# A change to a kernel

A Trainium2 kernel in Tile. Each change is traced through the code before it is run; then its result is given, and at the end why.

## The inputs

From the reference program:

~~~python
D_MODEL = 1024
BATCH = 1
SEQ = 256
DEPTH = 2
N_MEM = 256
EPS = 1e-6
A_WIDTH = D_MODEL // 2
A_CONV = 3
B_HEADS = 8
B_HEAD_DIM = D_MODEL // (2 * B_HEADS)
DILATED_PATTERN = ((128, 1), (512, 4), (2048, 16))
C_HEADS = 8
C_HEAD_DIM = D_MODEL // C_HEADS
C_CONV = 4
C_CHUNK = 64
X_HEADS = 4
X_HEAD_DIM = 64
D_FF = 2816
N_EXPERTS = 8
TOP_K = 2
D_FF_EXPERT = D_FF // 2
N_EVEN = (DEPTH + 1) // 2
N_ODD = DEPTH // 2
N_META = 16
BLOCK = 128
D_INNER = 2 * D_MODEL
SSD_HEAD_DIM = 64
SSD_HEADS = D_INNER // SSD_HEAD_DIM
SSD_GROUPS = 8
SSD_HEADS_PER_GROUP = SSD_HEADS // SSD_GROUPS
SSD_STATE = 128
CONV_WIDTH = 4
CONV_DIM = D_INNER + 2 * SSD_GROUPS * SSD_STATE
ATTN_HEAD_DIM = 64
ATTN_Q_HEADS = D_MODEL // ATTN_HEAD_DIM
ATTN_KV_HEADS = ATTN_Q_HEADS // 4
ATTN_REP = ATTN_Q_HEADS // ATTN_KV_HEADS
D_ATTN = ATTN_Q_HEADS * ATTN_HEAD_DIM
D_KV = ATTN_KV_HEADS * ATTN_HEAD_DIM
WINDOW = 128
ROPE_THETA = 10000.0
N_BRANCH = 2
D_FF_2 = 4 * D_MODEL
def setup_inputs(seed=0):
    out = dict(first_inputs(seed))
    for name, value in second_inputs(seed + 1).items():
        if name != "x":
            out[name + "_2"] = value
    return out
def setup_inputs(seed=0):
    import zlib
    import numpy as np
    out = dict(_drawn_inputs(seed))
    spreads = {}
    factors = {'norm_xattn': 8.0,
     'ev_k_norm': 2.894,
     'xa_q_norm': 2.935,
     'norm1_g_2': 3.955,
     'b_gate_2': 8.0,
     'conv_b_2': 8.0,
     'd_skip_2': 64.0,
     'ssd_norm_g_2': 5.996,
     'q_norm_g_2': 8.0,
     'k_norm_g_2': 8.0,
     'sinks_2': 26.243,
     'norm2_g_2': 2.953}
    for name, (base, spread) in spreads.items():
        noise = np.random.default_rng([zlib.crc32(name.encode()), seed]).standard_normal(out[name].shape)
        drawn = base * np.exp(spread * noise) if base else spread * noise
        out[name] = jnp.asarray(drawn.astype(out[name].dtype))
    for name, factor in factors.items():
        out[name] = (out[name] * factor).astype(out[name].dtype)
    return out
~~~

## The kernel

This version passes the check below. Parts that the changes do not touch are left out, as marked.

~~~python
import numpy as np
import concourse.bass as bass
from concourse import mybir
F32 = mybir.dt.float32
F32R = mybir.dt.float32r
AF = mybir.ActivationFunctionType
ALU = mybir.AluOpType
AX = mybir.AxisListType
P = 128
D = 1024
T1 = 256
META = 16
T2 = 272
EPS = 1e-6
BIG = 1e30
WCOLS = 2048
COMMON = {
    "acc": (T2, 1), "sq": (T2, 2), "hn": (T2, 2), "rb": (T2, 1), "hsq": (T2, 2), "cv": (T2, 2), "sth": (T2, 2),
    "W": (512, 2), "rsv": (72, 3), "rtok": (4, 2), "hst": (24, 4), "den": (16, 2), "am": (16, 6), "gain2": (1, 4),
    "xt": (2 * T2, 24),
}
RINGS_A = {
    "xe": (2 * T2, 4), "tA": (T2, 3), "tB": (T2, 3), "tC": (T2, 3), "yv": (T2, 2), "L": (T2, 12), "KV": (2 * T2, 5), "xk": (2 * T2, 2),
    "oa": (P, 2),
}
RINGS_B = {
    "yv": (T2, 2), "L": (T1, 16), "lv": (7 * P, 1), "B": (512, 12), "vp": (T1, 4), "on": (T1, 4), "vn": (T1, 4),
    "S": (P, 4), "kd": (P, 4), "oa": (P, 4), "jk": (P, 1),
# ... lines 29 to 35 stand in the diff
    "xe": (2 * T2, 8), "tA": (T2, 2), "tB": (T2, 2), "tC": (256, 1), "yv": (256, 2), "L": (T2, 15), "KV": (2 * T2, 3),
    "mask": (432, 1), "vb": (256, 1), "E": (1024, 2), "q0": (P, 2), "dt": (96, 6), "ac": (384, 1),
# ... lines 38 to 43 stand in the diff
BV = [(0, 72), (72, 72), (144, 128)]
def _tiles(w, cols, c):
    k = w.shape[0]
    w = w[:, cols]
# ... lines 48 to 92 left out
    p.add("iota", np.tile(i[None, :], (P, 1)))
    e = np.arange(8)
    p.add("before", np.tile((e[None, :] < e[:, None]).reshape(1, 64), (P, 1)))
# ... lines 96 to 104 left out
    p.rope = np.concatenate([cos.T[i % 32], sin.T[i % 32] * sign[:, None].astype(np.float32)], axis=1)
# ... lines 106 to 108 left out
    add = np.where(ok, 0.0, -BIG).astype(np.float32)
# ... lines 110 to 194 left out
class Net:
    def __init__(self, tc, A, soff, coff, ctx, first):
        self.tc, self.nc, self.A = tc, tc.nc, A
# ... lines 198 to 207 left out
        self.uid, self.loads, self.rings = 0, 0, {}
# ... lines 209 to 214 left out
        self.first = self.load(first, 8)
# ... lines 216 to 222 left out
        for tag, (words, bufs) in rings.items():
            self.rings[tag] = (pool, words, bufs)
    def C(self, name):
        o, n = self.coff[name]
        return self.cst[:, o:o + n]
# ... lines 228 to 230 left out
    def wt(self, shape, tag):
        pool, words, bufs = self.rings[tag]
        self.uid += 1
        t = pool.tile([P, words], F32, name=f"{tag}_{self.uid}", tag=tag, bufs=bufs)
        n = int(np.prod(shape[1:]))
        v = t[:shape[0], :n]
        if len(shape) == 3:
            v = v.rearrange("p (a b) -> p a b", b=shape[2])
        elif len(shape) == 4:
            v = v.rearrange("p (a b c) -> p a b c", b=shape[2], c=shape[3])
        return v
    def xt(self, tag="xt"):
        pool, words, bufs = self.rings[tag]
        self.uid += 1
        return pool.tile([P, 2, T2], F32R, name=f"{tag}_{self.uid}", tag=tag, bufs=bufs)
# ... lines 246 to 251 left out
    def load(self, ap, kt):
# ... lines 253 to 255 left out
        out = []
        step = kt if n <= WCOLS // 2 else (kt + 1) // 2
# ... lines 258 to 264 stand in the diff
            self.nc.sync.dma_start(raw, ap[:, k0 * c:k0 * c + m])
            out.append((m // c, c, raw))
        return out
    def weights(self, ap, kt):
        nc = self.nc
        out = []
        for t, c, raw in ap if isinstance(ap, list) else self.load(ap, kt):
            self.uid += 1
            hi = self.whi.tile([P, WCOLS // 2], F32R, name=f"whi_{self.uid}", tag="whi")
            lo = self.wlo.tile([P, WCOLS // 2], F32R, name=f"wlo_{self.uid}", tag="wlo")
# ... lines 275 to 278 left out
    def mm3(self, out, wh, wl, x, t0, t1, start, stop):
        mm = self.nc.tensor.matmul
# ... lines 281 to 287 stand in the diff
            wk = self.weights(ap, kt)
            cols = [(s, min(P, wk[0][0].shape[1] - s)) for s in range(0, wk[0][0].shape[1], P)]
            for group in [cols] if fresh else [[c] for c in cols]:
                ps = [self.mm()[:w, :t1 - t0] for s, w in group]
                for k, (wh, wl) in enumerate(wk):
                    for p, (s, w) in zip(ps, group):
                        self.mm3(p, wh[:, s:s + w], wl[:, s:s + w], X[k], t0, t1, k == 0, k == kt - 1)
# ... lines 295 to 300 stand in the diff
        kt = len(X)
        for j, ap in enumerate(aps):
            wk = self.weights(ap, kt)
            c = wk[0][0].shape[1]
            for b, (o, n) in enumerate(blocks):
# ... lines 306 to 311 left out
                evac(j, b, ps)
    def split(self, dst, src, scale=None):
        nc = self.nc
        if scale is None:
            nc.scalar.activation(dst[:, 0], src, AF.Copy)
            nc.vector.tensor_tensor(out=dst[:, 1], in0=src, in1=dst[:, 0], op=ALU.subtract)
        else:
            nc.scalar.activation(dst[:, 0], src, AF.Copy, scale=scale)
            nc.vector.scalar_tensor_tensor(out=dst[:, 1], in0=src, scalar=scale, in1=dst[:, 0],
                                           op0=ALU.mult, op1=ALU.subtract)
    def rsqrt(self, out, in_, scale, n, eps=EPS):
        nc = self.nc
        V = nc.vector
        t = self.wt([P, 3, n], "rsv")
        v, a, y = (t[:, i, :] for i in range(3))
        V.tensor_scalar(out=v, in0=in_, scalar1=scale, scalar2=eps, op0=ALU.mult, op1=ALU.add)
# ... lines 328 to 331 left out
        V.tensor_scalar(out=y.bitcast(I32), in0=v.bitcast(I32), scalar1=1, scalar2=None, op0=ALU.logical_shift_right)
        V.tensor_scalar(out=y.bitcast(I32), in0=y.bitcast(I32), scalar1=-1.0, scalar2=float(0x5f3759df),
                        op0=ALU.mult, op1=ALU.add)
# ... lines 335 to 338 left out
    def rms(self, src, gain, T, blocks, pre, both=None, rb=None):
        nc = self.nc
        X = [self.xt() for _ in range(8)]
# ... lines 342 to 365 left out
        cols = blocks + (both or [])
# ... lines 367 to 388 left out
    def head_stats(self, sqs, blocks, scale, row=None):
        nc = self.nc
        nh, nb = 2 * len(sqs), len(blocks)
        ps = self.sm()
# ... lines 393 to 401 left out
        V = nc.vector
        p3 = ps[:, :nb * nh].rearrange("p (b h) -> p b h", b=nb)
        bc = row[:, :nb].unsqueeze(2).to_broadcast((P, nb, nh))
        V.tensor_tensor(out=r3, in0=p3, in1=bc, op=ALU.mult)
        V.tensor_tensor(out=r3, in0=r3, in1=bc, op=ALU.mult)
        self.rsqrt(r, r, scale, nb * nh)
        V.tensor_tensor(out=r3, in0=r3, in1=bc, op=ALU.mult)
# ... lines 409 to 411 left out
        ps = self.sm()
# ... lines 413 to 431 left out
    def hv(self, t0=META):
        return [self.h[:, k, t0:] for k in range(8)]
    def residual(self, t0=META):
        def evac(m, ps):
# ... lines 436 to 440 left out
    def even_mixer(self):
        nc, A = self.nc, self.A
        X, rb, r = self.rms(self.hv(), self.S("norm_mix0"), T1, B1, pre=False)
# ... lines 444 to 454 left out
        self.first = None
# ... lines 456 to 461 left out
        cnt, add = (self.wt([P, 2, 256], "KV") for _ in range(2))
# ... lines 463 to 467 left out
        V = [self.wt([P, 512], "KV") for _ in range(2)]
# ... lines 469 to 471 left out
        Y = [self.xt() for _ in range(8)]
        for b in range(2):
# ... lines 474 to 476 left out
            for h in range(8):
# ... lines 478 to 487 left out
                pr = self.wt([P, T2], "tB")[:, :n]
# ... lines 489 to 510 left out
        st = {}
# ... lines 512 to 532 left out
    def cross_kv(self, l):
        nc, A = self.nc, self.A
# ... lines 535 to 539 left out
        X, _, _ = self.rms(mem, self.S(f"norm_mem{l}"), T1, B1, pre=True)
# ... lines 541 to 561 left out
    def cross(self, l, kv):
        nc, A = self.nc, self.A
        k, v = kv
        X, _, r = self.rms(self.hv(), self.S(f"norm_xattn{l}"), T1, B1, pre=None)
        q = [self.xt() for _ in range(2)]
        sqs = []
        def qev(m, ps):
# ... lines 569 to 575 left out
        Y = [self.xt() for _ in range(2)]
        for b in range(2):
            for j in range(2):
                o = self.wt([P, P], "oa")
                first = None
                for u in range(2):
# ... lines 582 to 592 left out
                    pr = self.wt([P, T2], "tB")[:, :T1]
                    nc.scalar.activation(pr, ps, AF.Exp, scale=rq[:, b, h:h + 1], bias=m[:, 1:2], accum_out=m[:, 2:3])
                    tp = self.sm()
                    first = tp if first is None else first
# ... lines 597 to 609 left out
    def swiglu(self):
        nc, A = self.nc, self.A
        X, rb, _ = self.rms(self.hv(), self.S("norm_ffn0"), T1, B1, pre=False)
        st = {}
# ... lines 614 to 635 left out
        V = nc.vector
        t = self.wt([P, 4, n], "W")
        a, s, s2, p = (t[:, i, :] for i in range(4))
        V.scalar_tensor_tensor(out=a, in0=x, scalar=-1.0, in1=x, op0=ALU.mult, op1=ALU.max)
        nc.scalar.activation(s, a, AF.Exp, scale=-1.0)
        V.tensor_scalar(out=a, in0=s, scalar1=2.0, scalar2=None, op0=ALU.add)
        V.reciprocal(a, a)
        V.tensor_tensor(out=s, in0=s, in1=a, op=ALU.mult)
        V.tensor_tensor(out=s2, in0=s, in1=s, op=ALU.mult)
        V.tensor_scalar(out=p, in0=s2, scalar1=1.0 / 17, scalar2=None, op0=ALU.mult)
        for c in (15, 13, 11, 9, 7, 5, 3):
            V.scalar_tensor_tensor(out=p, in0=p, scalar=1.0 / c, in1=s2, op0=ALU.add, op1=ALU.mult)
        V.scalar_tensor_tensor(out=p, in0=p, scalar=1.0, in1=s, op0=ALU.add, op1=ALU.mult)
        V.tensor_scalar(out=a, in0=x, scalar1=0.0, scalar2=None, op0=ALU.max)
        V.scalar_tensor_tensor(out=out, in0=p, scalar=2.0, in1=a, op0=ALU.mult, op1=ALU.add)
    def conv(self, ps, w, n, bias=None):
# ... lines 652 to 664 left out
        nc.scalar.activation(th, x, AF.Tanh, scale=0.5)
        nc.vector.scalar_tensor_tensor(out=out, in0=th, scalar=1.0, in1=x, op0=ALU.add, op1=ALU.mult)
    def delta_mixer(self):
        nc, A = self.nc, self.A
        V, G, mm = nc.vector, nc.gpsimd, nc.tensor.matmul
        rb = self.wt([P, T2], "rb")[:, :T1]
        Xu, X, r = self.rms(self.hv(), self.S("norm_mix1"), T1, B1, pre=False, both=[], rb=rb)
        gates = [None] * 8
        def gate(m, ps):
# ... lines 674 to 690 left out
        V.tensor_scalar(out=beta, in0=beta, scalar1=0.5, scalar2=0.5, op0=ALU.mult, op1=ALU.add)
        V.tensor_tensor(out=tmp, in0=tp[:, :, 8:16], in1=self.S("oddtb").unsqueeze(1).to_broadcast((P, 2, 8)), op=ALU.add)
# ... lines 693 to 695 left out
        V.scalar_tensor_tensor(out=g, in0=g, scalar=-1.0, in1=ea.unsqueeze(1).to_broadcast((P, 2, 8)),
                               op0=ALU.mult, op1=ALU.mult)
# ... lines 698 to 702 left out
        V.tensor_scalar(out=sc[:, 3, :], in0=cs[:, 0:16], scalar1=-1.0, scalar2=None, op0=ALU.mult)
        nc.scalar.activation(sc[:, 4, :], sc[:, 2, :], AF.Exp)
        V.tensor_scalar(out=sc[:, 5, :], in0=sc[:, 4, :], scalar1=-1.0, scalar2=None, op0=ALU.mult)
        V.tensor_tensor(out=dl[:, 0, :], in0=cs[:, 16:24], in1=gc[:, 0, :], op=ALU.subtract)
        nc.scalar.activation(dl[:, 0, :], dl[:, 0, :], AF.Exp)
        og = self.wt([P, 1], "dog")
        V.tensor_scalar(out=og, in0=self.S("odog"), scalar1=0.5, scalar2=None, op0=ALU.mult)
# ... lines 710 to 713 left out
        Y = [self.xt() for _ in range(8)]
        st, heads = {}, {}
        blk = lambda b: slice(b * P, b * P + P)
        def pair(i):
            T = [[st[(2 * i + u, n)] for n in range(3)] for u in range(2)]
            hs = slice(2 * i, 2 * i + 2)
            ub = lambda t: t.rearrange("p (u b) -> p u b", u=2)
            hb = lambda t: t[:, :, hs].rearrange("p b u -> p u b")
# ... lines 722 to 743 left out
            E, x = (self.wt([P, 4, P], "B") for _ in range(2))
# ... lines 745 to 797 left out
            two = [slice(2 * u, 2 * u + 2) for u in range(2)]
            return [(2 * i + u, T[u], x[:, t, :], at[:, t, :], c[:, t], vs[:, t], kds[:, u:u + 1], rq2[:, t])
                    for u, t in enumerate(two)]
        def head(h, T, X, at, c, vs, kds, rq2):
# ... lines 802 to 825 left out
            oa = self.wt([P, P], "oa")
# ... lines 827 to 845 left out
        def finish(h):
            to = self.sm()[:, :256]
            for b in range(2):
                self.transpose(to[:, blk(b)], heads[h][:, b, :])
            yv = self.wt([P, T1], "yv")
            V.scalar_tensor_tensor(out=yv, in0=to, scalar=og, in1=gates[h], op0=ALU.mult, op1=ALU.mult)
            self.split(Y[h][:, :, :T1], yv)
# ... lines 853 to 858 left out
        for i in range(4):
            self.linear([A["od_in"][j] for j in range(3 * i, 3 * i + 3)], X, 0, T1, inev, m0=6 * i)
            steps = pair(i)
# ... lines 862 to 871 left out
        for _ in range(5):
# ... lines 873 to 879 left out
        for ps in acc:
# ... lines 881 to 891 left out
    def route(self):
        nc, A = self.nc, self.A
        V = nc.vector
        X, _, rtok = self.rms(self.hv(), self.S("norm_ffn1"), T1, B1, pre=None)
# ... lines 896 to 901 left out
        V.tensor_tensor(out=lg, in0=tp.rearrange("p (b e) -> p b e", b=2),
                        in1=rtok[:, :2].unsqueeze(2).to_broadcast((P, 2, 8)), op=ALU.mult)
        U = [[self.xt("xe") for _ in range(4)] for _ in range(2)]
        for b in range(2):
            for j in range(4):
                tp = self.sm()
                for part in range(2):
                    for i in range(2):
                        self.transpose(tp[:, part * 256 + i * P:part * 256 + i * P + P],
                                       X[2 * j + i][:, part, b * P:b * P + P].bitcast(F32))
                self.copy(b + j, U[b][j][:, :, :256], tp.rearrange("p (a c) -> p a c", a=2))
        rank = self.wt([P, 2, 8], "rt")
        four = (P, 2, 8, 8)
        mine, other = lg.unsqueeze(3).to_broadcast(four), lg.unsqueeze(2).to_broadcast(four)
        before = self.C("before").rearrange("p (a b) -> p a b", a=8).unsqueeze(1).to_broadcast(four)
        gt, eq = (self.wt([P, 2, 8, 8], "rt2") for _ in range(2))
        V.tensor_tensor(out=eq, in0=other, in1=mine, op=ALU.is_equal)
        V.tensor_tensor(out=gt, in0=other, in1=mine, op=ALU.is_gt)
        V.tensor_tensor(out=eq, in0=eq, in1=before, op=ALU.mult)
        V.tensor_tensor(out=gt, in0=gt, in1=eq, op=ALU.add)
        V.tensor_reduce(out=rank, in_=gt, op=ALU.add, axis=AX.X)
        o1, o2, mk, cb, t = (self.wt([P, 2, 8], "rt") for _ in range(5))
        V.tensor_scalar(out=o1, in0=rank, scalar1=0.0, scalar2=None, op0=ALU.is_equal)
        V.tensor_scalar(out=o2, in0=rank, scalar1=1.0, scalar2=None, op0=ALU.is_equal)
        V.tensor_tensor(out=mk, in0=o1, in1=o2, op=ALU.add)
        ps = self.sm()[:, :24]
        mm = nc.tensor.matmul
        mm(ps[:, 0:8], self.C("strict"), mk[:, 0, :], start=True, stop=True)
        mm(ps[:, 8:16], self.C("strict"), mk[:, 1, :], start=True, stop=False)
# ... lines 931 to 933 left out
        pos = self.wt([P, 2, 8], "rt")
        V.scalar_tensor_tensor(out=pos, in0=ps[:, 0:16].rearrange("p (b e) -> p b e", b=2), scalar=1.0, in1=mk,
                               op0=ALU.add, op1=ALU.mult)
        V.tensor_scalar(out=pos, in0=pos, scalar1=-1.0, scalar2=None, op0=ALU.add)
        G = self.places(pos)
        v = self.wt([P, 3, 2], "rt")
        V.tensor_reduce(out=v[:, 0, :], in_=lg, op=ALU.max, axis=AX.X)
        V.tensor_tensor(out=t, in0=o2, in1=lg, op=ALU.mult)
        V.tensor_reduce(out=v[:, 1, :], in_=t, op=ALU.add, axis=AX.X)
        V.tensor_tensor(out=v[:, 1, :], in0=v[:, 1, :], in1=v[:, 0, :], op=ALU.subtract)
        nc.scalar.activation(v[:, 1, :], v[:, 1, :], AF.Exp)
        V.tensor_scalar(out=v[:, 2, :], in0=v[:, 1, :], scalar1=1.0, scalar2=None, op0=ALU.add)
        V.reciprocal(v[:, 2, :], v[:, 2, :])
        V.tensor_tensor(out=v[:, 1, :], in0=v[:, 1, :], in1=v[:, 2, :], op=ALU.mult)
# ... lines 948 to 952 left out
        V.tensor_reduce(out=most, in_=ps[:, 16:24], op=ALU.max, axis=AX.X)
        self.most = self.const.tile([P, 1], mybir.dt.int32, name="most")
        V.tensor_copy(self.most, most)
        rc = self.wt([P, 2, 8, 2], "rt")
        for b in range(2):
            V.tensor_copy(rc[:, b, :, 0], rtok[:, b:b + 1].to_broadcast((P, 8)))
        V.tensor_copy(rc[:, :, :, 1], cb)
        return U, pos, rc, G
    def places(self, pos):
# ... lines 962 to 980 stand in the diff
                    for b in range(2):
                        mm(ps[:, part * 256:part * 256 + 256], U[b][k // 2][:, part, (k % 2) * P:(k % 2) * P + P],
                           cols[b].rearrange("p e s -> p (e s)"), start=b == 0, stop=b == 1)
                self.copy(k if pr == 0 else 0, xg[k][:, :, :256], ps.rearrange("p (a c) -> p a c", a=2))
            gT = self.wt([P, 2, T1], "KV").bitcast(F32R)
            tp = self.sm()
            for i in range(2):
                for b in range(2):
                    self.transpose(tp[:, i * 256 + b * P:i * 256 + b * P + P], cols[b][:, i, :].bitcast(F32))
            nc.scalar.activation(gT, tp.rearrange("p (a c) -> p a c", a=2), AF.Copy)
            ys = []
            for i in range(2):
                e = 2 * pr + i
                ps = self.sm()[:, :2]
                for b in range(2):
                    mm(ps, cols[b][:, i, :].bitcast(F32), rc[:, b, e, :], start=b == 0, stop=b == 1)
# ... lines 997 to 1003 left out
                def hidden(n, gate, up):
                    t, a = self.wt([P, n], "sth"), self.wt([P, n], "cv")
# ... lines 1006 to 1018 stand in the diff
                    for k, (wh, wl) in enumerate(wk):
                        xh, xl = (xg[k][:, q, i * P:i * P + P] for q in range(2))
# ... lines 1021 to 1034 stand in the diff
                        for n in range(2):
                            s = slice(512 * n, 512 * n + 512)
# ... lines 1037 to 1039 left out
                y = [self.xt() for _ in range(4)]
                for c in range(4):
                    self.split(y[c][:, :, :256], po[c // 2][:, (c % 2) * 256:(c % 2) * 256 + 256], scale=cs)
                ys.append(y)
            for m in range(8):
                ps = self.mm()[:, :T1]
                for i in range(2):
                    for part in range(2):
                        mm(ps, ys[i][m // 2][:, part, (m % 2) * P:(m % 2) * P + P], gT[:, i, :],
                           start=i + part == 0, stop=i + part == 2)
                self.residual()(m, ps)
    def rope(self, t, out):
        nc = self.nc
        ps = self.sm()[:, :T2]
        nc.tensor.matmul(ps, self.C("swap"), t, start=True, stop=True)
        a = self.wt([P, T2], "tB")
        nc.vector.tensor_tensor(out=a, in0=ps, in1=self.ropes[:, 1, :], op=ALU.mult)
        nc.gpsimd.tensor_tensor(out=t, in0=t, in1=self.ropes[:, 0, :], op=ALU.mult)
        nc.vector.tensor_tensor(out=out, in0=t, in1=a, op=ALU.add)
    def second_start(self):
        nc, A = self.nc, self.A
        self.ropes = self.wt([P, 2, T2], "KV")
        nc.sync.dma_start(self.ropes.rearrange("p a b -> p (a b)"), A["rope"])
# ... lines 1063 to 1067 left out
        for t, s, c in ((self.identr, self.ident, 1.0), (self.upaddr, self.C("upadd"), 1.0),
                        (self.onesr, self.ones[:64, :16], 1.0), (self.hsel, self.C("hsel")[:64], 1.0),
                        (self.nsel, self.C("hsel")[:64], -1.0)):
            nc.scalar.activation(t, s, AF.Copy, scale=c)
    def attention(self, l, Xu, X, r, t0, Y):
        nc, A = self.nc, self.A
        V, mm = nc.vector, nc.tensor.matmul
        kt = self.wt([P, 2, T2], "KV")
        sqs, raw = [], []
        def kev(m, ps):
            t = self.wt([P, T2], "tA")
            nc.scalar.activation(t, ps, AF.Copy)
            raw.append(t)
            s = self.wt([P, T2], "hsq")
            nc.scalar.activation(s, ps, AF.Square)
            sqs.append(s)
        self.linear([self.first if self.first else A[f"k{l}"][0]], Xu, 0, T2, kev, fresh=True)
        self.first = None
        rk = self.head_stats(sqs, B2, 1.0 / 64, r)
        for j in range(2):
            bc = self.head_bcast(rk, j, B2)
            V.scalar_tensor_tensor(out=raw[j], in0=raw[j], scalar=self.S(f"kg{l}"), in1=bc, op0=ALU.mult, op1=ALU.mult)
            self.rope(raw[j], kt[:, j, :])
        va, vb = self.wt([72, 2, 256], "KV"), self.wt([P, 256], "vb")
        vt = [va[:, 0, :], va[:, 1, :], vb]
        vcol = [r[:72, 0:1], r[:72, 3:4], r[:, 2:3]]
        def vev(j, b, ps):
            if b:
                V.tensor_scalar(out=vt[b], in0=ps, scalar1=vcol[b], scalar2=None, op0=ALU.mult)
            else:
                nc.scalar.activation(vt[b], ps, AF.Copy, scale=vcol[b])
        self.linear_tok([A[f"v{l}"][0]], Xu, BV, vev)
        nsink = self.wt([P, 16], "ms")
        V.tensor_scalar(out=nsink, in0=self.S(f"sink{l}"), scalar1=-1.0, scalar2=None, op0=ALU.mult)
        yield
        def qev(m, ps):
            t = self.wt([P, T2], "tA")
            nc.scalar.activation(t, ps, AF.Copy, scale=self.S(f"qg{l}"))
# ... lines 1106 to 1124 stand in the diff
                n = 144 if b == 1 else T2
                msk = self.amask[:, 0:144] if b == 1 else self.amask[:, 144:144 + T2]
                q0 = B2[b][0]
                for j in range(4):
                    den, mx, es = (self.wt([P, 2], "am") for _ in range(3))
                    o = self.wt([P, P], "oa")
                    first = None
                    for u in range(2):
# ... lines 1133 to 1136 left out
                        V.tensor_tensor_reduce(out=s, in0=ps, in1=msk, scale=rqs[i // 4][:, b, i % 4:i % 4 + 1],
                                               scalar=nsink[:, 8 * jp + i:8 * jp + i + 1], op0=ALU.add, op1=ALU.min,
                                               accum_out=mx[:, u:u + 1])
                        nc.scalar.activation(s, s, AF.Exp, scale=-1.0, bias=mx[:, u:u + 1], accum_out=den[:, u:u + 1])
                        tp = self.sm()
                        first = tp if first is None else first
# ... lines 1143 to 1155 left out
                        nc.scalar.activation(es[:, u:u + 1], es[:, u:u + 1], AF.Exp)
                        V.tensor_tensor(out=den[:, u:u + 1], in0=den[:, u:u + 1], in1=es[:, u:u + 1], op=ALU.add)
# ... lines 1158 to 1183 stand in the diff
        bc = lambda t: t.unsqueeze(2).to_broadcast((META, 8, META))
        ps = [self.sm()[:META, :64] for _ in range(2)]
# ... lines 1186 to 1196 left out
        V.tensor_tensor(out=s, in0=s, in1=am, op=ALU.subtract)
        mx, den, es = (self.wt([META, 8], "ms") for _ in range(3))
        sink = self.S(f"sink{l}")[:META, 8 * jp:8 * jp + 8]
        V.tensor_reduce(out=mx, in_=s, op=ALU.min, axis=AX.X)
        V.scalar_tensor_tensor(out=mx, in0=sink, scalar=-1.0, in1=mx, op0=ALU.mult, op1=ALU.min)
        V.tensor_tensor(out=s, in0=s, in1=bc(mx), op=ALU.subtract)
        nc.scalar.activation(s, s, AF.Exp, scale=-1.0)
        V.tensor_reduce(out=den, in_=s, op=ALU.add, axis=AX.X)
        V.tensor_tensor(out=es, in0=mx, in1=sink, op=ALU.add)
        nc.scalar.activation(es, es, AF.Exp)
        V.tensor_tensor(out=den, in0=den, in1=es, op=ALU.add)
        V.reciprocal(den, den)
        V.tensor_tensor(out=s, in0=s, in1=bc(den), op=ALU.mult)
# ... lines 1210 to 1225 left out
    def ssd_start(self, l, X, t0):
        nc, A = self.nc, self.A
        V, mm = nc.vector, nc.tensor.matmul
# ... lines 1229 to 1231 left out
        for b, (o, _) in enumerate(B2):
# ... lines 1233 to 1237 left out
        V.tensor_tensor(out=ac, in0=tp.rearrange("p (b h) -> p b h", b=3), in1=bc3(self.S(f"dtb{l}")), op=ALU.add)
        self.softplus(flat(dt), flat(ac), 96)
        nc.scalar.activation(cd[:, 0, :], self.S(f"alog{l}"), AF.Exp)
        V.scalar_tensor_tensor(out=adt, in0=dt, scalar=-1.0, in1=bc3(cd[:, 0, :]), op0=ALU.mult, op1=ALU.mult)
# ... lines 1242 to 1259 left out
        pos = self.wt([64, 384], "ac").bitcast(F32R)
# ... lines 1261 to 1279 left out
    def ssd_decay(self, g, pos):
        mm = self.nc.tensor.matmul
        E = self.wt([P, 2, 512], "E")
# ... lines 1283 to 1296 left out
    def ssd_group(self, l, g, st, E, xs, B, C, sz, t0, Y):
        nc = self.nc
        V, mm = nc.vector, nc.tensor.matmul
        dt, ea, dd, cd, pos, cw, E0 = st
# ... lines 1301 to 1306 left out
        for i in range(2):
            self.transpose(tp[:M, i * P:i * P + P], xs[i][:, :M])
# ... lines 1309 to 1315 left out
        S = [self.wt([P, 256], "yv") for _ in range(2)]
        nc.scalar.activation(S[0], sp[:, :256], AF.Copy)
        if not t0:
            x0 = self.wt([P, 256], "tB")[:M]
            V.tensor_tensor(out=h4(x0), in0=h4(tp[:M, :256]), in1=b4(dt[:M, 0, hs], M, 64), op=ALU.mult)
            cb = tp[:M, 384:384 + M]
            mm(cb, B[:, :M], C[:, :M], start=True, stop=True)
# ... lines 1323 to 1325 left out
                mm(sp[:M, 256 + i * 64:320 + i * 64], e[:, i, :], x0[:, i * 64:i * 64 + 64], start=True, stop=True)
            y0 = self.wt([P, 256], "tC")[:M]
# ... lines 1328 to 1333 stand in the diff
            o = M + P * b
            mm(bt[:, P + P * b:2 * P + P * b], B[:, o:o + P], C[:, o:o + P], start=True, stop=True)
        B1t = self.wt([P, P], "q0")
        nc.scalar.activation(B1t, bt[:, :P], AF.Copy)
# ... lines 1338 to 1343 stand in the diff
                self.transpose(xp[:, 256 * b + P * i:256 * b + P * i + P], xs[i][:, M + P * b:M + P * b + P])
        x4 = lambda t: t.rearrange("p (b h d) -> p b h d", b=2, h=4)
        b24 = lambda t: t[:, 1:3, hs].unsqueeze(3).to_broadcast((P, 2, 4, 64))
        xd = self.wt([P, 256], "tA")
# ... lines 1348 to 1357 stand in the diff
                e = E[:, i // 2, (i % 2) * 256 + b * P:(i % 2) * 256 + b * P + P]
                c = 256 * b + 64 * i
                mm(yd[:, c:c + 64], e, xt[:, c:c + 64], start=True, stop=True)
        for b in range(2):
            mm(yo[:, 256 * b:256 * b + 256], C[:, M + P * b:M + P * b + P], S[b], start=True, stop=True)
# ... lines 1363 to 1368 stand in the diff
                self.transpose(yT[:, 256 * i + P * b:256 * i + P * b + P], yt[:, 256 * b + P * i:256 * b + P * i + P])
        for i in range(2):
            D1 = D_[:, 2 * g + i:2 * g + i + 1]
            if not t0:
                V.scalar_tensor_tensor(out=xs[i][:, :M], in0=xs[i][:, :M], scalar=D1,
                                       in1=tp[:, 416 + i * M:416 + i * M + M], op0=ALU.mult, op1=ALU.add)
            V.scalar_tensor_tensor(out=xs[i][:, M:], in0=xs[i][:, M:], scalar=D1, in1=yT[:, 256 * i:256 * i + 256],
                                   op0=ALU.mult, op1=ALU.add)
        sq = []
        for i in range(2):
            V.tensor_tensor(out=sz[i][:, t0:], in0=xs[i][:, t0:], in1=sz[i][:, t0:], op=ALU.mult)
# ... lines 1380 to 1385 stand in the diff
            mm(ss[:, b:b + 1], sq[0][:, o:o + P], self.ones[:, 0:1], start=True, stop=True)
# ... lines 1387 to 1392 stand in the diff
        for i in range(2):
            yn = self.wt([P, T2], "hn")
            V.scalar_tensor_tensor(out=yn[:, t0:], in0=sz[i][:, t0:], scalar=SG[:, 2 * g + i:2 * g + i + 1],
                                   in1=bc[:, t0:], op0=ALU.mult, op1=ALU.mult)
            self.split(Y[2 * g + i][:, :, t0:], yn[:, t0:])
    def mixers(self, l, Xu, X, r, t0):
# ... lines 1399 to 1410 stand in the diff
                t = self.wt([P, T2], "L")
                if i < 4:
                    m = (2 * g + i) if i < 2 else (16 + g if i == 2 else 24 + g)
                    c = self.conv(ps, cw[:, 4 * m:4 * m + 4], T2, bias=cw[:, 128 + m:129 + m])
                    th = self.wt([P, T2], "sth")
                    nc.scalar.activation(th, c, AF.Tanh)
                    V.scalar_tensor_tensor(out=t, in0=th, scalar=1.0, in1=c, op0=ALU.add, op1=ALU.mult)
                    (xs if i < 2 else bcs).append(t)
                else:
# ... lines 1420 to 1431 stand in the diff
        t0 = META if l == 1 else 0
        Xu, X, r = self.rms(self.hv(0), self.S(f"norm1{l}"), T2, B2, pre=False, both=[BV[1]])
        hb = self.wt([P, 16], "ms")
# ... lines 1435 to 1442 stand in the diff
            nc.scalar.activation(th[:, t0:], ps, AF.Tanh, scale=0.5, bias=self.hb[0][:, m:m + 1])
            st[m] = th
        def sev(m, ps):
            a = self.wt([P, T2], "hn")
            V.scalar_tensor_tensor(out=a[:, t0:], in0=st[m][:, t0:], scalar=1.0, in1=ps, op0=ALU.add, op1=ALU.mult)
            V.tensor_tensor(out=a[:, t0:], in0=a[:, t0:], in1=ag[m][:, t0:], op=ALU.add)
            x = self.xt()
            self.split(x[:, :, t0:], a[:, t0:], scale=0.5)
            mg.append(x)
        for c in range(4):
            self.linear([A[f"gs{l}"][c]], X, t0, T2, gev, m0=2 * c)
            self.linear([A[f"sd{l}"][2 * c + i] for i in range(2)], Ys, t0, T2, sev, m0=2 * c)
        self.linear([A[f"wo{l}"][i] for i in range(4)], mg, t0, T2, self.residual(t0))
        if l == 0 and self.stop == "h1_0" or l == 1 and self.stop == "h1_1":
            return
        T = T2 - t0
        X, rb, _ = self.rms(self.hv(t0), self.S(f"norm2{l}"), T, B1 if t0 else B2, pre=False)
# ... lines 1460 to 1462 left out
        def up(m, ps):
            a = self.wt([P, T2], "tA")[:, :T]
            nc.scalar.activation(a, ps, AF.Relu)
            b = self.wt([P, T2], "tB")[:, :T]
            V.tensor_tensor(out=b, in0=a, in1=a, op=ALU.mult)
            hid[m] = self.xt("xe" if m % 16 > 7 else "xt")
# ... lines 1469 to 1476 left out
def body(tc, A, outs, soff, coff, stop=None):
    from contextlib import ExitStack
    with ExitStack() as ctx:
        two = stop is not None and stop.startswith("h")
# ... lines 1481 to 1486 left out
        if not two:
            with tc.tile_pool(name="keep", bufs=1) as n.keep:
                with tc.tile_pool(name="wka", bufs=1) as wk:
# ... lines 1490 to 1501 left out
                with tc.tile_pool(name="wkb", bufs=1) as wk:
# ... lines 1503 to 1506 left out
                with tc.tile_pool(name="wkc", bufs=1) as wk:
                    n.use(RINGS_C, wk)
                    n.cross(1, kv1)
# ... lines 1510 to 1519 stand in the diff
        with tc.tile_pool(name="wk2", bufs=1) as wk:
# ... lines 1521 to 1528 left out
def kernel(**inputs):
    import concourse.bacc as _bacc
    import concourse.tile as _tile
    from concourse.bass_utils import run_bass_kernel_spmd as _run
# ... lines 1533 to 1542 left out
~~~

## The check

Each version is built for the chip and then run in the instruction-level simulator with its race detector on. The run must end, and the outputs must be finite and agree with the reference within bounds. A version can fail by a data race, a semaphore race, a deadlock, NaN or inf, wrong values, a read of memory that it has not written, or a refusal by the build. The simulator fills memory that was never written with NaN and refuses most reads of bytes that still belong to an earlier tile. Tile gives a tile its slot at its first write; tiles of one tag take their slots in the order in which the code first writes them, while other ready work may be reordered; a deadlock over slots is found when the kernel is built.

## Change 1, to the kernel above

~~~diff
--- before.py
+++ after.py
@@ -29,7 +29,7 @@
     "ba": (T2, 1), "dsc": (128, 1), "dea": (32, 1), "dog": (1, 1), "dz": (1, 1), "dhs": (48, 3), "dos": (2, 4), "dfo": (2, 4),
 }
 RINGS_C = {
-    "xe": (2 * T2, 8), "raw2": (WCOLS // 2, 2), "tB": (T2, 2), "tC": (T2, 2), "act": (512, 9), "KV": (2 * T2, 6), "oa": (P, 2),
+    "xe": (2 * T2, 8), "raw2": (WCOLS // 2, 3), "tB": (T2, 2), "tC": (T2, 2), "act": (512, 7), "KV": (2 * T2, 6), "oa": (P, 2),
     "ba": (T2, 1), "rt": (32, 10), "rt2": (128, 2), "slot": (2, 16),
 }
 RINGS2 = {
@@ -38,6 +38,8 @@
     "cw": (176, 1), "e0": (512, 1), "fr": (336, 1), "gp": (4, 4), "oa": (P, 2), "at": (T2, 2), "mt": (128, 1),
     "ms": (16, 6), "W2": (512, 2),
 }
+MOE_LATE = 20
+DOWN_LATE = 2
 C_SCALE = 128 ** -0.5
 B1 = [(0, 128), (128, 128)]
 B2 = [(0, 16), (16, 128), (144, 128)]
@@ -258,7 +260,7 @@
         for k0 in range(0, kt, step):
             m = min(kt - k0, step) * c
             self.loads += 1
-            if "raw2" in self.rings and self.loads % 3 == 0:
+            if "raw2" in self.rings and self.loads % 2 == 0:
                 raw = self.wt([P, m], "raw2")
             else:
                 raw = self.wraw.tile([P, WCOLS // 2], F32, name=f"raw_{self.uid}_{k0}", tag="raw")[:, :m]
@@ -281,7 +283,13 @@
         mm(out, wh, x[:, 0, t0:t1], start=start, stop=False)
         mm(out, wh, x[:, 1, t0:t1], start=False, stop=False)
         mm(out, wl, x[:, 0, t0:t1], start=False, stop=stop)
-    def linear(self, aps, X, t0, t1, evac, m0=0, fresh=False):
+    def linear(self, *a, **k):
+        for _ in self.steps(*a, **k):
+            pass
+    def finish(self, steps):
+        for _ in steps:
+            pass
+    def steps(self, aps, X, t0, t1, evac, m0=0, fresh=False):
         kt = len(X)
         m = m0
         for ap in aps:
@@ -295,6 +303,7 @@
                 for p in ps:
                     evac(m, p)
                     m += 1
+                    yield
             fresh = False
     def linear_tok(self, aps, X, blocks, evac):
         mm = self.nc.tensor.matmul
@@ -962,19 +971,25 @@
         G = [[self.wt([P, 4, P], "KV").bitcast(F32R) for _ in range(2)] for _ in range(2)]
         for e in range(8):
             for b in range(2):
-                self.nc.vector.tensor_scalar(out=G[b][e // 4][:, e % 4, :], in0=self.C("iota"),
-                                             scalar1=pos[:, b, e:e + 1], scalar2=None, op0=ALU.is_equal)
+                self.place(G[b][e // 4][:, e % 4, :], pos[:, b, e:e + 1])
         return G
+    def place(self, out, pos):
+        self.nc.vector.tensor_scalar(out=out, in0=self.C("iota"), scalar1=pos, scalar2=None, op0=ALU.is_equal)
     def moe_round(self, U, pos, rc, G, first):
         nc, A = self.nc, self.A
         V, mm = nc.vector, nc.tensor.matmul
         if first:
             p2 = self.wt([P, 2, 8], "rt")
             V.tensor_scalar(out=p2, in0=pos, scalar1=-float(first), scalar2=None, op0=ALU.add)
-            G = self.places(p2)
         for pr in range(4):
             xg = [self.xt() for _ in range(8)]
-            cols = [G[b][pr // 2][:, 2 * (pr % 2):2 * (pr % 2) + 2, :] for b in range(2)]
+            if first:
+                cols = [self.wt([P, 2, P], "hsq").bitcast(F32R) for _ in range(2)]
+                for b in range(2):
+                    for i in range(2):
+                        self.place(cols[b][:, i, :], p2[:, b, 2 * pr + i:2 * pr + i + 1])
+            else:
+                cols = [G[b][pr // 2][:, 2 * (pr % 2):2 * (pr % 2) + 2, :] for b in range(2)]
             for k in range(8):
                 ps = self.sm()
                 for part in range(2):
@@ -1006,13 +1021,14 @@
                     nc.scalar.activation(t, gate, AF.Tanh, scale=s2[:, 0:1])
                     V.scalar_tensor_tensor(out=t, in0=t, scalar=1.0, in1=gate, op0=ALU.add, op1=ALU.mult)
                     V.scalar_tensor_tensor(out=a, in0=up, scalar=s2[:, 1:2], in1=t, op0=ALU.mult, op1=ALU.mult)
+                    yield
                     tp = self.sm()[:, :n]
                     for o in range(0, n, P):
                         self.transpose(tp[:, o:o + P], a[:, o:o + P])
                     at = self.wt([P, 2, n], "act").bitcast(F32R)
                     self.split(at, tp)
                     act.extend(at[:, :, o:o + P] for o in range(0, n, P))
-                gate = None
+                gate, late = None, iter(())
                 for j in range(11):
                     wk = self.weights(A["moe_gu"][e, j], 8)
                     ps = self.mm()[:, :256]
@@ -1021,14 +1037,18 @@
                         mm(ps, xh, wh, start=k == 0, stop=False)
                         mm(ps, xl, wh, start=False, stop=False)
                         mm(ps, xh, wl, start=False, stop=k == 7)
-                    if j == 10:
-                        hidden(P, ps[:, :P], ps[:, P:])
-                    elif j % 2:
-                        hidden(256, gate, ps)
+                    if j == 10 or j % 2:
+                        self.finish(late)
+                        late = hidden(P, ps[:, :P], ps[:, P:]) if j == 10 else hidden(256, gate, ps)
+                        next(late)
                     else:
+                        if j >= MOE_LATE:
+                            self.finish(late)
                         gate = ps
                 po = [self.mm() for _ in range(2)]
                 for c in range(6):
+                    if c == DOWN_LATE:
+                        self.finish(late)
                     wk = self.weights(A["moe_down"][e, c] if c < 5 else A["moe_last"][e, 0], 2 if c < 5 else 1)
                     for d, (wh, wl) in enumerate(wk):
                         f = 2 * c + d
@@ -1106,19 +1126,19 @@
             s = self.wt([P, T2], "hsq")
             nc.scalar.activation(s, ps, AF.Square)
             sqs.append(s)
-            o = self.wt([P, T2], "L")
-            self.rope(t, o)
-            qall.append(o)
+            if m == 0:
+                two = self.xt("xe").bitcast(F32)
+                qall.extend(two[:, u, :] for u in range(2))
+            self.rope(t, qall[len(qall) - 2 + m])
         def queries(i):
             sqs.clear()
-            self.linear([A[f"q{l}"][i]], X if i > 1 else Xu, 0, T2, qev)
+            yield from self.steps([A[f"q{l}"][i]], X if i > 1 else Xu, 0, T2, qev)
             rq = self.head_stats(sqs, B2, 1.0 / 64, None if i > 1 else r)
             V.tensor_scalar(out=rq, in0=rq, scalar1=-0.125, scalar2=None, op0=ALU.mult)
             rqall.append(rq)
         qall, rqall = [], []
         for i in range(2):
-            queries(i)
-        yield
+            yield from queries(i)
         for jp in range(2):
             qt, rqs = qall[4 * jp:4 * jp + 4], rqall[2 * jp:2 * jp + 2]
             for b in (1, 2):
@@ -1158,26 +1178,21 @@
                         V.reciprocal(den[:, u:u + 1], den[:, u:u + 1])
                         V.tensor_scalar(out=o[:, lo:lo + 64], in0=tp[:, 384:448], scalar1=den[:, u:u + 1],
                                         scalar2=None, op0=ALU.mult)
+                        if u == 0:
+                            yield
                     self.transpose(first[:, :P], o)
                     self.split(Y[4 * jp + j][:, :, q0:q0 + P], first[:, :P])
+                    yield
                     if not jp and (b, j) in ((1, 2), (2, 1)):
-                        queries(2 + (b == 2))
-                    yield
+                        yield from queries(2 + (b == 2))
             if not t0:
                 self.meta_queries(l, jp, qt, kt, rqs, va, Y)
-    def attention_out(self, l, X, Y, t0):
-        nc, A = self.nc, self.A
-        V = nc.vector
-        ag = []
-        def gev(m, ps):
-            ag.append(self.wt([P, T2], "L"))
-            nc.scalar.activation(ag[m][:, t0:], ps, AF.Tanh, scale=0.5, bias=self.hb[1][:, m:m + 1])
+    def attention_out(self, l, Y, ag, t0):
+        A, V = self.A, self.nc.vector
         def aev(m, ps):
             a = ag[m][:, t0:]
             V.scalar_tensor_tensor(out=a, in0=a, scalar=1.0, in1=ps, op0=ALU.add, op1=ALU.mult)
-        self.linear([A[f"ga{l}"][c] for c in range(4)], X, t0, T2, gev)
         self.linear([A[f"ad{l}"][c] for c in range(4)], Y, t0, T2, aev)
-        return ag
     def meta_queries(self, l, jp, qt, kt, rqs, va, Y):
         nc = self.nc
         V, mm = nc.vector, nc.tensor.matmul
@@ -1328,6 +1343,7 @@
             V.tensor_copy(y0, sp[:M, 256:])
             for i in range(2):
                 self.transpose(tp[:, 416 + i * M:416 + i * M + M], y0[:, i * P:i * P + P])
+        yield
         bt = self.sm()[:, :384]
         self.transpose(bt[:, :P], B[:, M:M + P])
         for b in range(2):
@@ -1338,6 +1354,7 @@
         for p in range(2):
             e = E[:, p].rearrange("p (i t) -> p i t", i=2)
             V.tensor_tensor(out=e, in0=e, in1=bt[:, P:].unsqueeze(1).to_broadcast((P, 2, 256)), op=ALU.mult)
+        yield
         xp = self.sm()
         for b in range(2):
             for i in range(2):
@@ -1348,10 +1365,12 @@
         V.tensor_tensor(out=h4(xd), in0=h4(xp[:, :256]), in1=b4(dd[:, 1, hs], P, 64), op=ALU.mult)
         xt = self.wt([P, 512], "W2")
         V.tensor_tensor(out=x4(xt), in0=x4(xp), in1=b24(dt), op=ALU.mult)
+        yield
         sp = self.sm()[:, :256]
         mm(sp, B1t, xd, start=True, stop=True)
         V.tensor_tensor(out=h4(S[1]), in0=h4(S[0]), in1=b4(cd[:, 1, hs], P, 64), op=ALU.mult)
         V.tensor_tensor(out=S[1], in0=S[1], in1=sp, op=ALU.add)
+        yield
         yd, yo = self.sm(), self.sm()
         for b in range(2):
             for i in range(4):
@@ -1363,6 +1382,7 @@
         yt = self.wt([P, 512], "W2")
         V.tensor_tensor(out=x4(yt), in0=x4(yo), in1=b24(ea), op=ALU.mult)
         V.tensor_tensor(out=yt, in0=yt, in1=yd, op=ALU.add)
+        yield
         yT = self.sm()
         for i in range(2):
             for b in range(2):
@@ -1380,6 +1400,7 @@
             sq.append(self.wt([P, T2], "sq"))
             nc.scalar.activation(sq[i][:, t0:], sz[i][:, t0:], AF.Square, scale=0.5)
         V.tensor_tensor(out=sq[0][:, t0:], in0=sq[0][:, t0:], in1=sq[1][:, t0:], op=ALU.add)
+        yield
         ss = self.sm()
         blocks = list(enumerate(B2))[1 if t0 else 0:]
         for b, (o, n) in blocks:
@@ -1387,6 +1408,7 @@
         r = self.wt([P, 4], "gp")
         b0 = blocks[0][0]
         self.rsqrt(r[:, b0:3], ss[:, b0:3], 1.0 / 256, 3 - b0)
+        yield
         bc = self.sm()[:, :T2]
         for b, (o, n) in blocks:
             mm(bc[:, o:o + n], r[:n, b:b + 1].to_broadcast((n, P)), self.ident[:n, :n], start=True, stop=True)
@@ -1399,12 +1421,14 @@
         nc, A = self.nc, self.A
         V = nc.vector
         Ya = [self.xt() for _ in range(8)]
-        Ys = [self.xt("xe") for _ in range(8)] + [self.xt() for _ in range(8)]
         att = self.attention(l, Xu, X, r, t0, Ya)
         next(att)
         st = self.ssd_start(l, X, t0)
         cw = st[5]
-        next(att)
+        for _ in range(4):
+            next(att)
+        Ys = []
+        chain = iter(())
         for g in range(8):
             xs, bcs, sz = [], [], []
             def ev(i, ps):
@@ -1420,12 +1444,27 @@
                     self.silu2(t[:, t0:], ps)
                     sz.append(t)
             E = self.ssd_decay(g, st[4])
-            self.linear([A[f"ssd{l}"][3 * g + c] for c in range(2)], X, 0, T2, ev)
-            self.linear([A[f"ssd{l}"][3 * g + 2]], X, t0, T2, ev, m0=4)
-            self.ssd_group(l, g, st, E, xs, bcs[0], bcs[1], sz, t0, Ys)
-            for _ in range(3):
+            for part in (self.steps([A[f"ssd{l}"][3 * g + c] for c in range(2)], X, 0, T2, ev),
+                         self.steps([A[f"ssd{l}"][3 * g + 2]], X, t0, T2, ev, m0=4)):
+                for _ in part:
+                    next(chain, None)
+                    next(att, None)
+            for _ in chain:
                 next(att, None)
-        return Ya, Ys
+            Ys += [self.xt("xe" if g < 2 or g > 5 else "xt") for _ in range(2)]
+            chain = self.ssd_group(l, g, st, E, xs, bcs[0], bcs[1], sz, t0, Ys)
+        ag = []
+        def gev(m, ps):
+            ag.append(self.wt([P, T2], "L"))
+            nc.scalar.activation(ag[m][:, t0:], ps, AF.Tanh, scale=0.5, bias=self.hb[1][:, m:m + 1])
+        for _ in self.steps([A[f"ga{l}"][c] for c in range(4)], X, t0, T2, gev):
+            next(chain, None)
+            next(att, None)
+        for _ in chain:
+            pass
+        for _ in att:
+            pass
+        return Ya, Ys, ag
     def second_layer(self, l):
         nc, A = self.nc, self.A
         V = nc.vector
@@ -1435,8 +1474,8 @@
         V.tensor_scalar(out=hb[:, :8], in0=self.S(f"bgs{l}"), scalar1=0.5, scalar2=None, op0=ALU.mult)
         V.tensor_scalar(out=hb[:, 8:], in0=self.S(f"bga{l}"), scalar1=0.5, scalar2=None, op0=ALU.mult)
         self.hb = (hb[:, :8], hb[:, 8:])
-        Ya, Ys = self.mixers(l, Xu, X, r, t0)
-        ag = self.attention_out(l, X, Ya, t0)
+        Ya, Ys, ag = self.mixers(l, Xu, X, r, t0)
+        self.attention_out(l, Ya, ag, t0)
         st, mg = {}, []
         def gev(m, ps):
             th = self.wt([P, T2], "sth")
@@ -1510,10 +1549,10 @@
                     if done("xa1"):
                         return
                     r = n.route()
-                    n.moe_round(*r, 0)
                     most = tc.nc.values_load(n.most[0:1, 0:1], min_val=0, max_val=256)
                     with tc.If(most > P):
                         n.moe_round(*r, P)
+                    n.moe_round(*r, 0)
                     n.rings.pop("raw2")
                     if done("ffn1"):
                         return
~~~

### Trace

1. Hunks in order.
- `RINGS_C`: "raw2" 2 to 3 slots, "act" 9 to 7.
- New constants `MOE_LATE = 20`, `DOWN_LATE = 2`.
- `load`: every second load goes to "raw2" instead of every third.
- `linear` wraps the generator `steps`, which yields after each `evac`; `finish` drains a generator.
- `places` calls `place`; same instruction.
- `moe_round`: for `first`, `cols` become two "hsq" tiles per `pr`.
- `hidden` yields before its transposes; its tail is deferred through `late`; touches "sth", "cv", "act", `sm()`, list `act`.
- `qev`: rope output moves from "L" tiles to halves of "xe" tiles; `queries` is a generator; more yields in `attention`.
- `attention_out` loses the gate projection; `ssd_group` gains seven yields.
- `mixers`: `Ys` built per group, 8 "xe" and 8 "xt"; three streams interleaved; `ag` ("L") made here.
- `body`: the `If` round now precedes round 0.

2. Space. "raw2" grows 1024 words = 4096 B; "act" shrinks 2 × 512 words = 4096 B. Net zero. `RINGS2` is unchanged.

3. `finish`, `linear`. `linear` exhausts `steps`, so ordinary callers emit the same sequence. The `finish(h)` inside `delta_mixer` is a local name and does not meet the method.

4. Deferred `hidden`. j=1: `finish(late)` on the empty iterator, then `next(late)` writes `t` and `a`. j=2: even, 2 >= 20 false, `gate = ps`. j=3: tail of hidden 1 runs, then head of hidden 3. Likewise j=5, 7, 9. j=10: tail of hidden 9, then head of hidden 10. At that point `act` holds 5 × 2 = 10 entries, indices 0 to 9.
The down loop has `f = 2 * c + d`: c=0 uses 0, 1; c=1 uses 2, 3; at c=2 `finish(late)` appends index 10, which is used at c=5 (f=10). Every entry exists before its use.
Slots: "cv" has 2; `a` of hidden n is read by its transposes before hidden n+1's head is emitted, so one is live. "act": 6 tiles per expert in 7 slots; the next expert's second tile takes the slot of a tile whose readers are earlier matmuls. PSUM: `gate` and `up` are both read in the head, so `mm()` lifetimes do not lengthen. The late transposes write a separate `sm()` tile while the `po` groups are open; two live tiles do not share a bank, so the written-bits of `po` stay. The tail uses `n`, `a`, `act` only, all of this expert.

5. "hsq" `cols`. `[P, 2, P]` is 256 words in a 272-word slot; the tag has 2 slots and two tiles are live per `pr`. Writer: `place`, for b, i in 0..1, covering all 256 words, with `p2[:, b, 2*pr+i]`, index at most 7. Last readers: the `mm(ps, cols[b][:, i, :]..., rc...)` of expert i=1; `pr+1` reuses the slots afterwards. Earlier "hsq" tiles outside the `If` have their readers before it. The VectorE write through `.bitcast(F32R)` is an SBUF write of a 4-byte type.

6. Moving the `If` first. `U` (8 of 8 "xe"), `G` (4 of 6 "KV"), `pos`, `rc` now live across the block. Inside: `gT` uses the 2 free "KV" slots, which is why `places` left the block; no "xe" is taken. "rt" has 10 slots: printed allocations in `route` are rank, five, pos, v, rc, plus `lg` in left-out lines. Live across the `If`: `pos`, `rc`; `p2` finds a released slot. Both rounds add to `h` from `U`, so order changes rounding only. `self.most` is written in `route` before `values_load`. Whether "raw2" is also popped for later phases: `n.rings.pop("raw2")` stands unchanged.

7. Yields of `attention` after the first: queries 0 and 1 give 2 each if each weight tile has 256 columns (`qall[4*jp:4*jp+4]` and `two` agree), so 4, matching `range(4)`. The fourth `next` stops inside `queries(1)` after the second evac; its `head_stats` runs on the fifth. "hsq" holds these two squares; `ssd_decay` and `ev` show no "hsq". `jp=0` slices `rqall[0:2]` after that, complete. jp=0: 8 blocks × 2 + 2 × 2 = 20 yields; jp=1: 16. `qall[len-2+m]`: m=0 extends, gives len-2; m=1 gives len-1. Correct.

8. "xe" count, 8 slots. Queries take 4. `Ys` g=0, 1 take 4: total 8. g=6, 7 need 4 more, from the query tiles. Each group gives 6 steps, each one `next(att)`, plus the chain drain: the chain has 7 yields, 6 consumed, one drain trip. So g=0: 6, later groups 7 each: 6, 13, 20, 27, 34, 41. The 36 yields and the closing `meta_queries` (37th call) fall in g=5. Chain 6 runs during g=7, after all query reads. Whether `X` occupies "xe" is in left-out lines; the passing code gave 8 "xe" to `Ys` alongside it, so it is not there; `Xu` is made by `self.xt()` in `rms`.

9. "xt" count, 24 slots. `Xu` 8 and `X` 8 if both are "xt", `Ya` 8 written as attention proceeds. `Xu`'s last reader is `queries(1)`, before g=0. Then `X` 8 + `Ya` 8 + `Ys` g=2..5 8 = 24. It fits exactly. `mg` follows after `Ya` is released in `attention_out`, unchanged.

10. "L", 15 slots. A group holds 6; two groups overlap: 12. Chain g-1 ends in the drain of g, before g+1 allocates. At the end chain 7 holds 6 while `ag` grows: one per step. Chain: 7 yields, the eighth `next` ends it, so `ag[7]` is emitted just before the last segment: 6 + 8 = 14 ≤ 15.

11. Small rings shared by interleaved streams. "E": `RINGS2` has 2; E(g) and E(g-1) live; E(g+1) is written after chain g-1 ends; an E0 is in ring "e0". "tA" (2): `xd` lives across one yield; `qev`'s `t` dies within its evac; one step between. "W2" (2): `xt` spans segments 3 to 5, `yt` 5 to 6; other users are not printed. "q0" (2): `B1t` spans segments 2 to 4; `meta_queries` may take the tag in left-out lines. "sq" (2): held across one yield; only `rms` and the chain show it. "rsv" (3): `rq` storage is in left-out lines; "hst" has 4 for rk and four rq, as before.

12. PSUM `sm()` across yields. Chain: `bt`, `xp`, `yd`, `yo` are consumed before their yields. `tp` from segment 1 is read in segment 6 when `not t0` (`tp[:, 416 + i*M...]`): one bank held. Attention holds `first` across the u=0 yield. Peak: `tp`, `first`, then `yd, yo` together: 4. In the other interleaving, `tp`, `first`, score `ps`, second `tp`: the score tile is released before or near the second. The `sm` pool size is in left-out lines; `tp` + `yd` + `yo` already needed 3, and now 4 are needed in emission order when segment 5 falls between u=0 and u=1. `first` is released only by instructions emitted later on the same queues. With 8 banks and `mm` needing several, a size of 3 might deadlock; 4 would hold. The printed lines do not decide it.

13. Closures. `ev` binds `g`, `xs`, `sz` of the current trip; the chain received its own lists as arguments. `ev` with t0 writes only `sz[:, t0:]`, read the same way. `self.hb` is set before `mixers`. `Y[2g+i]` exists since `Ys` is extended before the chain is created.

14. Weighing. The counts for "xe", "xt", "L", "act", "KV" and "hsq" all close. No printed line shows a fault. The open risk is a slot deadlock on `sm()` (step 12), resting on unprinted lines. The riskiest printed access is the reuse of query "xe" slots, closed by `"xe" if g < 2 or g > 5`, with attention ending in g=5. The forecast is a pass.

Verdict before the run: it passes the check (chance of passing: 62 in 100).

### Result

The version deadlocked.

~~~text
DeadlockException: Deadlock detected!
Tile KV_1392_8392 (needed by I-8327, BassTileConditionalBlock from kernel.py::1553) is waiting for a slot of tag 'KV' of pool 'wkc' (bufs=6); only 4 of that tag's slots are held (by KV_1366_8272, KV_1367_8273, KV_1368_8274, KV_1369_8275), but this control-flow block can't start until as many are free as its body uses.
If the tiles on a line above must be live at the same time, raise bufs= for their tag or give some of them another tag.
  line 1577, in kernel: with _tile.TileContext(nc) as tc:
~~~

## Trying a fix

The message says that the conditional block cannot start: tag 'KV' of pool 'wkc' has bufs=6 and four slots are held, KV_1366 to KV_1369. Those four match the tiles of `G` that `places` writes in `route`. The change put `n.moe_round(*r, 0)` after the `If`, so `G` stays live across the block and two slots remain. The body writes `gT` in "KV" once for each of four `pr`, and the block wants its slots free beforehand; step 6 took two slots reused in turn as enough. A repair can take `gT` off "KV" while keeping the new order. An "xt" tile is already F32R, holds two rows of 272 words, and that tag's 24 slots are reused by `xg` and `y` anyway, so no space is added.

~~~diff
--- before.py
+++ after.py
@@ -998,5 +998,5 @@
                            cols[b].rearrange("p e s -> p (e s)"), start=b == 0, stop=b == 1)
                 self.copy(k if pr == 0 else 0, xg[k][:, :, :256], ps.rearrange("p (a c) -> p a c", a=2))
-            gT = self.wt([P, 2, T1], "KV").bitcast(F32R)
+            gT = self.xt()[:, :, :T1]
             tp = self.sm()
             for i in range(2):
~~~

The body of the `If` then takes nothing from "KV", so `G` may stay live through it. One `pr` holds 8 `xg`, one `gT` and 8 `y`: 17 of 24 "xt" slots. The next `xg` can need a 25th and waits for an earlier `xg`, whose readers were emitted before. The main risk is a second fault that the build had not reached, above all the `sm()` count of step 12 in the interleaved mixers. A pass is somewhat likelier than not. Chance of passing: 66 in 100.

The patched version passed the check.

The run confirms that the block can be scheduled with `G` live across it once `gT` leaves "KV"; it was not run on a chip. The patch cures the fault and keeps the moved `If`. It gives up a little "xt" room in both rounds: 17 + 8 = 25 tiles exceed 24 slots, where 16 + 8 just fitted. Other hunks passed only together, and no other printed place needs mending.

## Why change 1 failed

The rule comes from the message: a control-flow block "can't start until as many are free as its body uses". Here a slot of `G`, freed only by a reader after the block, therefore cannot count for it. `n.moe_round(*r, 0)`, the only printed reader of `G`, stands there after the change.

In the original kernel round 0 came first, so the `G` of `route` was dead when the block began.

On a chip. The build stops while the instructions are being ordered, so no program exists and nothing reaches a chip.

The trace in hindsight. Step 6 stood at the fault: "Inside: `gT` uses the 2 free "KV" slots, which is why `places` left the block". It counted the four held slots correctly. It then assumed that two free slots, taken by one `gT` after another, are enough for the block to start, and it took the author's apparent intent as the closing argument.

Step 14 is false where it says that the "KV" count closes, and where it says "No printed line shows a fault": `G = self.places(pos)`, the `gT` line and the moved `If` are all printed.

The `sm()` suspicion of step 12 did not come true: the patched version keeps those interleaving lines and passes. It also keeps the "hsq" `cols` of step 5.

To carry over. When tiles stay live across a control-flow block, here because a `tc.If` moved ahead of their last reader, count for each tag the slots held across the block. Compare the free remainder with the slots that the body uses over its unrolled trips, not with the tiles live at one moment. That is at most one slot for each tile of the tag that the body makes, and never more than `bufs`; here four `gT` tiles met two free slots. A count above `bufs` is not itself the fault: in the patched version the body makes 4 × 17 = 68 "xt" tiles on 24 slots and passes.
